# A change to a kernel

A Trainium2 kernel in raw Bass for eight cores. Each change is traced through the code before it is run; then its result is given, and at the end why.

## The inputs

From the reference program:

~~~python
D_MODEL = 1024
BATCH = 8
SEQ = 2048
DEPTH = 4
FOX_HEAD_DIM = 64
FOX_WIDTH = D_MODEL // 2
N_FOX_HEADS = FOX_WIDTH // FOX_HEAD_DIM
CONV_WIDTH = D_MODEL // 2
CONV_KERNEL = 3
N_MEM_HEADS = 4
MEM_HEAD_DIM = 128
MEM_WIDTH = N_MEM_HEADS * MEM_HEAD_DIM
MEM_TOKENS = 256
D_FF = -(-(8 * D_MODEL) // (3 * 256)) * 256
Q_BLOCK = 128
EPS = 1e-6
IN_SPLITS = (FOX_WIDTH, FOX_WIDTH, FOX_WIDTH, N_FOX_HEADS, CONV_WIDTH, CONV_WIDTH, CONV_WIDTH, D_MODEL, D_MODEL)
IN_WIDTH = sum(IN_SPLITS)
kernel_name = "fox_shortconv_gated_hybrid"
def setup_inputs(seed: int = 0) -> dict:
    key = jax.random.key(seed)
    ks = jax.random.split(key, 24)
    L, D = DEPTH, D_MODEL
    def w(k, shape, fan_in):
        return jax.random.normal(k, shape, jnp.float32) * (fan_in ** -0.5)
    def gain(k, shape):
        return 1.0 + 0.05 * jax.random.normal(k, shape, jnp.float32)
    return {
        "x": jax.random.normal(ks[0], (BATCH, SEQ, D), jnp.float32),
        "mem": jax.random.normal(ks[1], (BATCH, MEM_TOKENS, D), jnp.float32),
        "norm_mix": gain(ks[2], (L, D)),
        "w_in": w(ks[3], (L, D, IN_WIDTH), D),
        "b_f": 2.0 + 0.5 * jax.random.normal(ks[4], (L, N_FOX_HEADS), jnp.float32),
        "q_gain": gain(ks[5], (L, FOX_HEAD_DIM)),
        "k_gain": gain(ks[6], (L, FOX_HEAD_DIM)),
        "conv_w": w(ks[7], (L, CONV_KERNEL, CONV_WIDTH), CONV_KERNEL),
        "w_up_a": w(ks[8], (L, FOX_WIDTH, D), FOX_WIDTH),
        "w_up_b": w(ks[9], (L, CONV_WIDTH, D), CONV_WIDTH),
        "w_o": w(ks[10], (L, D, D), 2 * D),
        "norm_mem_q": gain(ks[11], (L, D)),
        "norm_mem_kv": gain(ks[12], (L, D)),
        "w_cq": w(ks[13], (L, D, MEM_WIDTH), D),
        "w_ckv": w(ks[14], (L, D, 2 * MEM_WIDTH), D),
        "cq_gain": gain(ks[15], (L, MEM_HEAD_DIM)),
        "ck_gain": gain(ks[16], (L, MEM_HEAD_DIM)),
        "w_co": w(ks[17], (L, MEM_WIDTH, D), MEM_WIDTH),
        "norm_ffn": gain(ks[18], (L, D)),
        "w_gu": w(ks[19], (L, D, 2 * D_FF), D),
        "w_down": w(ks[20], (L, D_FF, D), D_FF),
    }
~~~

## The kernel

This version passes the check below. Parts that the changes do not touch are left out, as marked.

~~~python
import numpy as np
import ml_dtypes
from contextlib import ExitStack
import concourse.bass as bass
import concourse.mybir as mybir
from concourse.bass_utils import run_bass_kernel_spmd
F32 = mybir.dt.float32
BF16 = mybir.dt.bfloat16
AF = mybir.ActivationFunctionType
ALU = mybir.AluOpType
D = 1024
T = 2048
DEPTH = 4
NB = 8
MEMT = 256
DFF = 2816
NCH = DFF // 128
EPS = 1e-6
NEG = -30000.0
ENGS = ("pe", "act", "dve", "pool", "sp")
class Res:
    __slots__ = ("w", "r", "tw", "tr", "live")
    def __init__(self):
        self.w = None
        self.r = {}
        self.tw = 0.0
        self.tr = 0.0
        self.live = None
class Op:
    __slots__ = ("eng", "fn", "deps", "signal", "dma_sem", "val", "clock")
    def __init__(self, eng, fn, dma_sem):
        self.eng = eng
        self.fn = fn
        self.deps = []
        self.signal = False
        self.dma_sem = dma_sem
        self.val = None
        self.clock = None
    def key(self):
        return self.dma_sem if self.dma_sem is not None else self.eng
class Sched:
    def __init__(self):
        self.all = []
        self.dma_keys = []
        self.last_dma = {}
        self.dma_eng = {}
# ... lines 47 to 77 left out
    def emit(self, nc, es, final_waits=()):
# ... lines 79 to 111 left out
        for e in ENGS:
            sems[e] = es.enter_context(nc.semaphore("sem_" + e))
        for k in self.dma_keys:
            sems[k] = es.enter_context(nc.semaphore("dsem_" + k))
# ... lines 116 to 123 left out
        block = es.enter_context(nc.Block())
        engobj = {"pe": "tensor", "act": "scalar", "dve": "vector", "pool": "gpsimd", "sp": "sync"}
        def make(e):
            def body(eng):
                for o, picked in plan[e]:
# ... lines 129 to 133 left out
                    elif o.signal:
                        ins.then_inc(sems[e], 1)
                if e == "sp":
                    for d in final_waits:
                        eng.wait_ge(sems[d.key()], real[id(d)])
            return body
        for e in ENGS:
            getattr(block, engobj[e])(make(e))
class Tile:
    __slots__ = ("ap", "lo", "hi", "rs", "name")
    def __init__(self, ap, lo, hi, name):
        self.ap = ap
        self.lo = lo
        self.hi = hi
        self.rs = lo + hi
        self.name = name
class Pool:
    def __init__(self, items):
        self.free = list(items)
    def get(self):
        best = min(self.free, key=lambda t: max(max(r.tw, r.tr) for r in t.rs))
        self.free.remove(best)
        return best
    def put(self, t):
        self.free.append(t)
    def t_avail(self):
        return min(max(max(r.tw, r.tr) for r in t.rs) for t in self.free)
class U:
    __slots__ = ("eng", "ev", "rd", "take", "space")
    def __init__(self, eng, ev=(), rd=(), take=(), space=()):
        self.eng = eng
        self.ev = ev
        self.rd = rd
        self.take = take
        self.space = space
class Thread:
    __slots__ = ("gen", "prio", "u", "name", "group", "slack")
    def __init__(self, gen, prio, name, group, slack):
        self.group = group
        self.slack = slack
        self.gen = gen
        self.prio = prio
        self.name = name
        self.u = None
def flat(xs):
    out = []
    for x in xs:
        if isinstance(x, Res):
            out.append(x)
        elif isinstance(x, Tile):
            out.extend(x.rs)
        else:
            out.extend(flat(x))
    return out
def _host_consts():
    cb = np.zeros((128, 14 * 128), np.float32)
    cb[:, 0:128] = np.eye(128)
    s = np.arange(128)[:, None]
    t = np.arange(128)[None, :]
    cb[:, 128:256] = np.where(s <= t, 0.0, NEG)
    cb[:64, 256:320] = 1.0 / 64
    cb[64:, 320:384] = 1.0 / 64
    cb[:, 384:512] = 1.0 / 128
    cb[:, 512:640] = 1.0 / 1024
    cb[:, 640:768] = 1.0
    for h in range(8):
        base = 64 if h % 2 == 0 else 0
        q0 = 768 + (h // 2) * 128 + base
        k0 = 768 + (4 + h // 2) * 128 + base
        for j, r in enumerate((h, 32 + h, 64 + h)):
            cb[r, q0 + j] = -1.0
            cb[r, k0 + 3 + j] = 1.0
        for j in range(3):
            cb[96, q0 + 3 + j] = 1.0
            cb[96, k0 + j] = 1.0
    return cb.astype(ml_dtypes.bfloat16)
PV_GMIX, PV_GMQ, PV_GMKV, PV_GFFN = 0, 32, 64, 96
PV_QG, PV_KG, PV_CQG, PV_CKG = 128, 132, 136, 140
PV_CONV = 144
PV_BF = 192
PV_N = 196
def _host_pvec(inp):
    pv = np.zeros((128, PV_N), np.float32)
    p = np.arange(128)
    for l in range(DEPTH):
        for k in range(8):
            pv[:, PV_GMIX + l * 8 + k] = inp["norm_mix"][l, k * 128 + p]
            pv[:, PV_GMQ + l * 8 + k] = inp["norm_mem_q"][l, k * 128 + p]
            pv[:, PV_GMKV + l * 8 + k] = inp["norm_mem_kv"][l, k * 128 + p]
            pv[:, PV_GFFN + l * 8 + k] = inp["norm_ffn"][l, k * 128 + p]
        pv[:, PV_QG + l] = inp["q_gain"][l, p % 64]
        pv[:, PV_KG + l] = inp["k_gain"][l, p % 64]
        pv[:, PV_CQG + l] = inp["cq_gain"][l, p]
        pv[:, PV_CKG + l] = inp["ck_gain"][l, p]
        for i in range(3):
            for c in range(4):
                pv[:, PV_CONV + (l * 3 + i) * 4 + c] = inp["conv_w"][l, i, c * 128 + p]
        for base in (0, 32, 64):
            pv[base:base + 8, PV_BF + l] = inp["b_f"][l]
    return pv
P_Q, P_K, P_V, P_Z, P_GB, P_GC, P_GA, P_GBM = 0, 4, 8, 12, 16, 20, 24, 32
P_UP, P_WO, P_CQ, P_CK, P_CV, P_CO = 40, 48, 56, 60, 64, 68
P_G, P_U, P_DN = 72, 94, 116
P_N = 140
PARTS = ((0, 7), (7, 7), (14, 8))
def _host_weights(inp):
    wp = np.zeros((DEPTH, P_N, 128, 8, 128), np.float32)
    wf = np.zeros((DEPTH, 128, 8, 96), np.float32)
    def put(l, p, w, k0=0):
        k = w.shape[0] // 128
        n = w.shape[1] // 128
        wp[l, p:p + n, :, k0:k0 + k, :] = w.reshape(k, 128, n, 128).transpose(2, 1, 0, 3)
    for l in range(DEPTH):
        wi = inp["w_in"][l]
        put(l, P_Q, wi[:, 0:512])
        put(l, P_K, wi[:, 512:1024])
        put(l, P_V, wi[:, 1024:1536])
        put(l, P_Z, wi[:, 1544:2056])
        put(l, P_GB, wi[:, 2056:2568])
        put(l, P_GC, wi[:, 2568:3080])
        put(l, P_GA, wi[:, 3080:4104])
        put(l, P_GBM, wi[:, 4104:5128])
        put(l, P_UP, inp["w_up_a"][l])
        put(l, P_UP, inp["w_up_b"][l], 4)
        put(l, P_WO, inp["w_o"][l])
        put(l, P_CQ, inp["w_cq"][l])
        put(l, P_CK, inp["w_ckv"][l])
        co = inp["w_co"][l].reshape(4, 128, 4, 2, 128)
        wp[l, P_CO:P_CO + 4] = co.transpose(2, 1, 3, 0, 4).reshape(4, 128, 8, 128)
        put(l, P_G, inp["w_gu"][l][:, :DFF])
        put(l, P_U, inp["w_gu"][l][:, DFF:])
        for i, (c0, n) in enumerate(PARTS):
            put(l, P_DN + 8 * i, inp["w_down"][l][c0 * 128:(c0 + n) * 128])
        fw = wi[:, 1536:1544].reshape(8, 128, 8).transpose(1, 0, 2)
        for base in (0, 32, 64):
            wf[l, :, :, base:base + 8] = fw
    return wp.reshape(DEPTH, P_N, 128, 1024), wf.reshape(DEPTH, 128, 768)
B_KV = 0
NKV = 8
KVB = 3584
B_MG = 0
B_CO = 16384
B_QM = 24576
B_Q = 28672
NQ = 3
B_AO = B_Q + NQ * 2048
B_XT = B_AO + 8192
B_KM = B_XT + 4096
B_VM = B_KM + 2048
B_AT = B_VM + 2048
NAT = 16
B_WS = B_AT + NAT * 1024
NWS = 6
B_WF = B_WS + NWS * 2048
NWF = 4
RB_BYTES = B_WF + NWF * 2048
GR = 512
FFN_US = 226.0
MIX_US = (290.0, 345.0)
PACE = 0.85
NS = 2.0
KV_AT = (2, 3, 4, 5)
def build(nl=DEPTH):
    nc = bass.Bass("TRN2", target_bir_lowering=False)
    x_d = nc.dram_tensor("x", [128, 4, 8, 512], F32, kind="ExternalInput").ap()
    mem_d = nc.dram_tensor("mem", [128, 4, 512], F32, kind="ExternalInput").ap()
    cbf_d = nc.dram_tensor("cbf", [128, 14 * 128], BF16, kind="ExternalInput").ap()
    pv_d = nc.dram_tensor("pvec", [128, PV_N], F32, kind="ExternalInput").ap()
    wp_d = nc.dram_tensor("wp", [DEPTH, P_N, 128, 1024], F32, kind="ExternalInput").ap()
    wf_d = nc.dram_tensor("wf", [DEPTH, 128, 768], F32, kind="ExternalInput").ap()
    out_d = nc.dram_tensor("out", [128, 4, 8, 512], F32, kind="ExternalOutput").ap()
    mn_d = nc.dram_tensor("memn", [128, 4, 512], F32).ap()
    kv_d = nc.dram_tensor("kvs", [4, 2, 128, KVB // 2], BF16).ap()
    es = ExitStack()
    with es:
        def sb(name, shape, dt):
            return es.enter_context(nc.sbuf_tensor(name, shape, dt))
        hT = sb("hT", [128, 4, 8, 512], F32)
        uT = sb("uT", [128, 4, 8, 512], BF16)
        RB = sb("RB", [128, RB_BYTES // 2], BF16)
        cbf = sb("cbf_s", [128, 14 * 128], BF16)
        pv = sb("pv_s", [128, PV_N], F32)
        pv2 = sb("pv2_s", [128, 16], F32)
        wfr = sb("wfr", [128, 8, 96], BF16)
        sm_t = sb("small", [128, 16], F32)
        cc_t = sb("ccar", [128, 8], F32)
        sq_t = [sb(f"sq{i}", [128, 512], BF16) for i in range(3)]
        f32_t = [sb(f"f32_{i}", [128, 514], F32) for i in range(6)]
        pt_t = [sb(f"pt{i}", [128, 512], BF16) for i in range(4)]
        ps_t = [es.enter_context(nc.psum_tensor(f"ps{i}", [128, 512], F32)) for i in range(8)]
        S = Sched()
        clk = {e: 0.0 for e in ENGS}
        def one(t, name):
            return Tile(t, [Res()], [Res()], name)
        banks = Pool([Tile(t, [Res()], [], f"ps{i}") for i, t in enumerate(ps_t)])
        sqp = Pool([one(t, f"sq{i}") for i, t in enumerate(sq_t)])
        f32p = Pool([one(t, f"f32_{i}") for i, t in enumerate(f32_t)])
        ptp = Pool([one(t, f"pt{i}") for i, t in enumerate(pt_t)])
        grl = [Res() for _ in range(RB_BYTES // GR)]
        grh = [Res() for _ in range(RB_BYTES // GR)]
        H = [[one(hT[:, tb, k, :], f"h{k}_{tb}") for tb in range(4)] for k in range(8)]
        UT = [[one(uT[:, tb, k, :], f"u{k}_{tb}") for tb in range(4)] for k in range(8)]
        r_const, r_pv2, r_wfr, r_carry, r_mn = Res(), Res(), Res(), Res(), [Res() for _ in range(4)]
        r_cc = [Res() for _ in range(4)]
        r_kvd = [[Res() for _ in range(2)] for _ in range(4)]
        IDENT = cbf[:, 0:128]
        MASKB = cbf[:, 128:256]
        BD64 = cbf[:, 256:384]
        ONES128 = cbf[:, 384:512]
        ONESD = cbf[:, 512:640]
        ONE1 = cbf[:, 640:768]
        EPSC = pv2[:, 12:13]
        def pcol(c):
            return pv[:, c:c + 1]
        fired = set()
        threads = []
        def fire(*name):
            fired.add(name)
        cur = [None]
        spent = {}
        def spawn(gen, prio, name="", group=None, slack=0.06):
            was = cur[0]
            th = Thread(gen, prio, name, group if group is not None else was.group if was else None, slack)
            step(th)
            cur[0] = was
        def step(th):
            cur[0] = th
            try:
                th.u = next(th.gen)
                if th not in threads:
                    threads.append(th)
            except StopIteration:
                if th in threads:
                    threads.remove(th)
        def prio(th):
# ... lines 369 to 374 left out
            return 0.5 if done < PACE * lead else th.prio
        def room(off, n):
            return all(r.live is None for r in grl[off // GR:(off + n) // GR])
        def start_of(u):
            t = clk["pe"] if u.eng == "pe" else 0.0
            for x in flat(u.rd() if callable(u.rd) else u.rd):
                t = max(t, x.tw)
            for p, n in u.take:
                t = max(t, p.t_avail())
            return t
        def may(u):
# ... lines 386 to 388 left out
            for p, n in u.take:
                if len(p.free) < n:
                    return False
            for off, n in u.space:
                if not room(off, n):
                    return False
            return True
        def run():
            while threads:
# ... lines 398 to 413 left out
                step(pick)
        def tile(off, nbytes, name, shape=None, dt=None):
            g = slice(off // GR, (off + nbytes + GR - 1) // GR)
            t = Tile(None, grl[g], grh[g], name)
            for r in t.rs:
                assert r.live is None, (name, r.live)
                r.live = name
            ap = RB[:, off // 2:(off + nbytes) // 2]
            t.ap = ap
            return t
        def drop(t):
            for r in t.rs:
                assert r.live == t.name, (t.name, r.live)
                r.live = None
# ... lines 428 to 442 left out
        LAT = {"pe": 0.25, "act": 0.1, "dve": 0.1, "pool": 0.1, "sp": 0.1}
        def A(eng, meth, reads, writes, n=512, **kw):
            rs, ws = flat(reads), flat(writes)
            t = clk[eng]
            for r in rs:
                t = max(t, r.tw)
            for w in ws:
                t = max(t, w.tw if eng != "pe" else 0.0, w.tr)
            o = S.op(eng, (meth, kw), reads=rs, writes=ws)
            end = t + span_of(eng, meth, n, kw)
            if eng == "pe" and cur[0] is not None and cur[0].group is not None:
                g = cur[0].group
                spent[g] = spent.get(g, 0.0) + span_of(eng, meth, n, kw)
            clk[eng] = end
            for r in rs:
                r.tr = max(r.tr, end)
            for w in ws:
                w.tw = end + LAT[eng]
                w.tr = 0.0
            return o
        def DMA(eng, key, reads, writes, mb=0.5, **kw):
            rs, ws = flat(reads), flat(writes)
            t = clk[eng]
            for r in rs:
                t = max(t, r.tw)
            for w in ws:
                t = max(t, w.tw, w.tr)
            o = S.op(eng, ("dma_start", kw), reads=rs, writes=ws, dma_sem=key)
            clk[eng] = t + 0.9
            clk["dma"] = max(clk.get("dma", 0.0), t) + mb * 5.0
            for r in rs:
                r.tr = max(r.tr, clk["dma"] + 2.0)
            for w in ws:
                w.tw = clk["dma"] + 2.0
                w.tr = 0.0
            return o
        def mm(bank, out, lhsT, rhs, start, stop, reads, n=512):
            A("pe", "matmul", reads, [bank], n=n, out=out, lhsT=lhsT, rhs=rhs, start=start, stop=stop)
        def proj(bank, w, wap, acts, nk):
            for k in range(nk):
                mm(bank, bank.ap[:, :], wap(k), acts[k].ap, k == 0, k == nk - 1, [w, acts[k]])
        def ln_exp(src, reads, dst, scale, bias=None, p=slice(0, 128), n=512):
            kw = {} if bias is None else {"bias": bias}
            rd = reads if bias is None else list(reads) + [r_pv2]
            A("act", "activation", rd, [dst], n=n, out=dst.ap[p, 0:n], in_=src, func=AF.Ln, **({"scale": 1.0} if bias is not None else {}), **kw)
            A("act", "activation", [dst], [dst], n=n, out=dst.ap[p, 0:n], in_=dst.ap[p, 0:n], func=AF.Exp, scale=scale)
        slots = {}
        def load(key, p, off, nb=2048):
            t = tile(off, nb, f"w{key}_{p}")
            DMA("pool", f"w{off}", [], [t], mb=0.4 * nb / 2048, out=t.ap, in_=wp_d[key[0], p][:, 0:nb // 2])
            t.ap = t.ap.rearrange("p (k c) -> p k c", c=128)
            slots[key, p] = t
            fire("w", key, p)
        def W(key, p):
            t = slots[key, p]
            return t, (lambda k: t.ap[:, k, :])
        def unload(key, p):
            drop(slots.pop((key, p)))
        def ring(seq, base, n):
            for i, (key, p, nb) in enumerate(seq):
                off = base + (i % n) * 2048
                yield U("pool", space=[(off, 2048)])
                load(key, p, off, nb)
# ... lines 506 to 518 left out
        def ffn_pieces():
            out = []
            for part, (c0, n) in enumerate(PARTS):
                out += [("gu", part, c) for c in range(c0 + (1 if part else 0), c0 + n)]
                if part < 2:
                    out.append(("gu", part + 1, PARTS[part + 1][0]))
                out += [("dn", part, m) for m in range(8)]
            return out
        def ffn_panels(key):
            seq = []
            for what, part, i in ffn_pieces():
                if what == "gu":
                    seq += [(key, P_G + i, 2048), (key, P_U + i, 2048)]
                else:
                    seq.append((key, P_DN + 8 * part + i, PARTS[part][1] * 256))
            return seq
        def norm_T(l, tb, gbase, ev, name):
            bank = None
            for k in range(8):
# ... lines 538 to 542 left out
                yield U("pe", rd=[sq])
                mm(bank, bank.ap[:, :], ONESD, sq.ap[:, :], k == 0, k == 7, [sq, r_const])
                sqp.put(sq)
            yield U("act", rd=[bank], take=[(f32p, 1)])
            rstd = f32p.get()
            ln_exp(bank.ap[:, :], [bank], rstd, -0.5, bias=EPSC)
            banks.put(bank)
            for k in range(8):
                yield U("dve", rd=[rstd])
                t = UT[k][tb]
                A("dve", "scalar_tensor_tensor", [H[k][tb], rstd, r_const], [t],
                  out=t.ap, in0=H[k][tb].ap, scalar=pcol(gbase + k), in1=rstd.ap[:, 0:512], op0=ALU.mult, op1=ALU.mult)
            f32p.put(rstd)
            fire(name, l, tb)
        def sigmoid(bank, t):
            A("act", "activation", [bank], [t], out=t.ap[:, 0:512], in_=bank.ap[:, :], func=AF.Exp, scale=-1.0)
            A("act", "activation", [t, r_pv2], [t], out=t.ap[:, 0:512], in_=t.ap[:, 0:512], func=AF.Ln, bias=pv2[:, 13:14], scale=1.0)
            A("act", "activation", [t], [t], out=t.ap[:, 0:512], in_=t.ap[:, 0:512], func=AF.Exp, scale=-1.0)
        def resid(bank, m, tb):
            A("dve", "tensor_tensor", [bank, H[m][tb]], [H[m][tb]], out=H[m][tb].ap, in0=bank.ap[:, :], in1=H[m][tb].ap, op=ALU.add)
            banks.put(bank)
        class Blocks:
            def __init__(self):
                self.held = set()
            @property
            def free(self):
                return [b for b in range(NKV) if b not in self.held and room(B_KV + b * KVB, KVB)]
            def when(self, b):
                g = slice((B_KV + b * KVB) // GR, (B_KV + (b + 1) * KVB) // GR)
                return max(max(r.tw, r.tr) for r in grl[g] + grh[g])
            def get(self):
                b = min(self.free, key=self.when)
                self.held.add(b)
                return b
            def t_avail(self):
                return min(self.when(b) for b in self.free)
        kvb = Blocks()
        ct = {}
        kt, qt, vt, ao, co, mg = {}, {}, {}, {}, {}, {}
        nq = [0]
        def f_path(key, tb, first):
            l = key[0]
            u = [UT[k][tb] for k in range(8)]
            if first:
                yield U("pool", space=[(B_XT, 2048)])
                if key[1] == 0:
                    DMA("pool", "wf", [], [r_wfr], mb=0.3, out=wfr[:, :, :], in_=wf_d[l])
                for b in range(2):
                    ct[b] = tile(B_XT + b * 1024, 1024, f"ct{key}_{b}")
                    A("dve", "memset", [], [ct[b].hi], ap=ct[b].ap[64:128, :], constant=1.0)
            yield U("pe", ev=[("u1", l, tb)] + ([] if first else [("ct", l, tb - 1)]), rd=u + [r_wfr], take=[(banks, 1), (f32p, 2)])
            fb, t, cf = banks.get(), f32p.get(), f32p.get()
            for k in range(8):
                mm(fb, fb.ap[0:96, :], wfr[:, k, :], u[k].ap, k == 0, k == 7, [r_wfr, u[k]])
            A("act", "activation", [fb, r_pv2], [t], out=t.ap[0:96, 0:512], in_=fb.ap[0:96, :], func=AF.Exp, bias=pv2[0:96, 8 + l:9 + l], scale=-1.0)
            A("act", "activation", [t, r_pv2], [t], out=t.ap[0:96, 0:512], in_=t.ap[0:96, 0:512], func=AF.Ln, bias=pv2[0:96, 13:14], scale=1.0)
            banks.put(fb)
            init = 0.0 if tb == 0 else sm_t[0:96, tb - 1:tb]
            c = ct[tb % 2]
            A("dve", "tensor_tensor_scan", [t, r_carry], [cf], out=cf.ap[0:96, 0:512], data0=t.ap[0:96, 0:512], data1=t.ap[0:96, 0:512],
              initial=init, op0=ALU.add, op1=ALU.max)
            A("dve", "tensor_copy", [cf], [r_carry], n=1, out=sm_t[0:96, tb:tb + 1], in_=cf.ap[0:96, 511:512])
            for p in (96, 64, 32):
                A("dve", "tensor_copy", [cf], [c], n=260, out=c.ap[0:p, :], in_=cf.ap[0:p, 0:512])
                if p > 32:
                    A("dve", "tensor_tensor", [cf, c], [cf], out=cf.ap[0:p, 0:512], in0=cf.ap[0:p, 0:512], in1=c.ap[0:p, :], op=ALU.subtract)
            f32p.put(t)
            f32p.put(cf)
            fire("ct", l, tb)
        def block(key, pr, tb):
            b = kvb.get()
            off = B_KV + b * KVB
            kt[key, pr, tb] = [tile(off + hh * 1024, 1024, f"k{key}_{pr}_{hh}_{tb}") for hh in range(2)]
            vt[key, pr, tb] = tile(off + 2048, 1536, f"v{key}_{pr}_{tb}")
            kvb.held.discard(b)
            return RB[:, off // 2:(off + KVB) // 2]
        def qkv(key, pr, tb):
            l = key[0]
            wk, wka = W(key, P_K + pr)
            wq, wqa = W(key, P_Q + pr)
            wv, wva = W(key, P_V + pr)
            u = [UT[k][tb] for k in range(8)]
            qs = nq[0] % NQ
            nq[0] += 1
            st = {}
            def part_a(which, w, wa, sq):
                pb = banks.get()
                proj(pb, w, wa, u, 8)
                A("act", "activation", [pb], [sq], out=sq.ap[:, :], in_=pb.ap[:, :], func=AF.Square)
                st[which] = (pb, sq)
            def part_b(which, gcol, tiles):
                pb, sq = st[which]
                msb, rstd = banks.get(), f32p.get()
                mm(msb, msb.ap[:, :], BD64, sq.ap[:, :], True, True, [sq, r_const])
                ln_exp(msb.ap[:, :], [msb], rstd, -0.5, bias=EPSC)
                for hh, t in enumerate(tiles):
                    p = slice(64 * hh, 64 * hh + 64)
                    A("dve", "scalar_tensor_tensor", [pb, rstd, r_const, r_pv2], [t.hi if hh else t.lo],
                      out=t.ap[p, :], in0=pb.ap[p, :], scalar=gcol[p, :], in1=rstd.ap[p, 0:512], op0=ALU.mult, op1=ALU.mult)
                for x in (pb, msb):
                    banks.put(x)
                sqp.put(sq)
                f32p.put(rstd)
            def aug(base, tiles):
                ab = banks.get()
                sel = cbf[:, base + pr * 128: base + (pr + 1) * 128]
                mm(ab, ab.ap[:, :], sel, ct[tb % 2].ap, True, True, [ct[tb % 2], r_const])
                for hh, t in enumerate(tiles):
                    p = slice(0, 64) if hh else slice(64, 128)
                    A("dve", "tensor_copy", [ab], [t.lo if hh else t.hi], out=t.ap[p, :], in_=ab.ap[p, :])
                banks.put(ab)
            yield U("pe", ev=[("u1", l, tb)], rd=u + [wk], take=[(banks, 1), (sqp, 2)])
            sqs = sqp.get(), sqp.get()
            part_a("k", wk, wka, sqs[0])
            yield U("pe", rd=[wq], take=[(banks, 1)])
            part_a("q", wq, wqa, sqs[1])
            yield U("pe", rd=[st["k"][1]], take=[(banks, 1), (f32p, 1), (kvb, 1)])
            whole = block(key, pr, tb)
            part_b("k", pcol(PV_KG + l), kt[key, pr, tb])
            qoff = B_Q + qs * 2048
            yield U("pe", rd=[st["q"][1]], take=[(banks, 1), (f32p, 1)], space=[(qoff, 2048)])
            qt[key, pr, tb] = [tile(qoff + hh * 1024, 1024, f"q{key}_{pr}_{hh}_{tb}") for hh in range(2)]
            part_b("q", pv2[:, l:l + 1], qt[key, pr, tb])
            yield U("pe", rd=[wv], take=[(banks, 1)])
            v = vt[key, pr, tb]
            v3 = v.ap.rearrange("p (i c) -> p i c", c=192)
            vb = banks.get()
            for ii in range(4):
                for k in range(8):
                    mm(vb, vb.ap[:, ii * 128:(ii + 1) * 128], u[k].ap[:, ii * 128:(ii + 1) * 128], wva(k), k == 0, k == 7, [wv, u[k]], n=128)
            vb3 = vb.ap[:, :].rearrange("p (a b) -> p a b", b=128)
            A("pool", "memset", [], [v], n=130, ap=v3[:, :, 64:128], constant=1.0)
            A("dve", "tensor_copy", [vb], [v], n=256, out=v3[:, :, 0:64], in_=vb3[:, :, 0:64])
            A("dve", "tensor_copy", [vb], [v], n=256, out=v3[:, :, 128:192], in_=vb3[:, :, 64:128])
            banks.put(vb)
            yield U("pe", ev=[("ct", l, tb)], rd=[ct[tb % 2]], take=[(banks, 1)])
            aug(768, qt[key, pr, tb])
            yield U("pe", rd=[ct[tb % 2]], take=[(banks, 1)])
            aug(1280, kt[key, pr, tb])
            fire("qkv", key, pr, tb)
            if tb < 2:
                DMA("sp", f"ks{pr}{tb}", kt[key, pr, tb] + [v], [r_kvd[pr][tb]], mb=0.4, out=kv_d[pr, tb], in_=whole)
        def qkv_all(key, after):
            l, hf = key
            for pr in range(4):
                if hf:
                    for tb in range(2):
                        yield U("sp", ev=after, take=[(kvb, 1)])
                        whole = block(key, pr, tb)
                        DMA("sp", f"kr{pr}{tb}", [r_kvd[pr][tb]], kt[key, pr, tb] + [vt[key, pr, tb]], mb=0.4, out=whole, in_=kv_d[pr, tb])
                        fire("qkv", key, pr, tb)
                for tb in (2 * hf, 2 * hf + 1):
                    yield U("pe", ev=after + [("w", key, P_K + pr), ("w", key, P_Q + pr), ("w", key, P_V + pr)])
                    yield from qkv(key, pr, tb)
                for p in (P_K, P_Q, P_V):
                    unload(key, p + pr)
            for b in range(2):
                drop(ct[b])
            fire("qkv", key)
        def att_s(key, queue):
            l, hf = key
            for pr in range(4):
                for j in (2 * hf, 2 * hf + 1):
                    for hh in range(2):
                        for i in range(4 * j + 4):
                            yield U("pe", ev=[("qkv", key, pr, j), ("qkv", key, pr, i // 4)], rd=lambda: [kt[key, pr, i // 4][hh], qt[key, pr, j][hh]], take=[(banks, 1), (ptp, 1)])
                            k_, q_ = kt[key, pr, i // 4][hh], qt[key, pr, j][hh]
                            r = i - 4 * j
                            c0 = 128 * max(r, 0)
                            n = 512 - c0
                            sbk, pt = banks.get(), ptp.get()
                            ii = (i % 4) * 128
                            mm(sbk, sbk.ap[:, 0:n], k_.ap[:, ii:ii + 128], q_.ap[:, c0:512], True, r < 0, [k_, q_], n=n)
                            if r >= 0:
                                mm(sbk, sbk.ap[:, 0:128], IDENT, MASKB, False, True, [r_const], n=128)
                            A("act", "activation", [sbk], [pt], n=n, out=pt.ap[:, 0:n], in_=sbk.ap[:, 0:n], func=AF.Exp)
                            banks.put(sbk)
                            queue.append((pr, j, hh, i, c0, n, pt))
                            fire("s", key, pr, j, hh, i)
                        drop(qt[key, pr, j][hh])
                for tb in range(2 * hf + 2):
                    for t in kt[key, pr, tb]:
                        drop(t)
        def att_pv(key, queue):
            l, hf = key
            for pr in range(4):
                for j in (2 * hf, 2 * hf + 1):
                    for hh in range(2):
                        ob = None
                        last = 4 * j + 3
                        vlo = 64 * hh
                        for i in range(last + 1):
                            ev = [("s", key, pr, j, hh, i)]
                            yield U("pe", ev=ev, rd=lambda: [queue[0][6]], take=[(banks, 1)] if ob is None else [])
                            _, _, _, _, c0, n, pt = queue.pop(0)
                            if ob is None:
                                ob = banks.get()
                            v = vt[key, pr, i // 4]
                            va = v.ap.rearrange("p (i c) -> p i c", c=192)[:, i % 4, vlo:vlo + 128]
                            mm(ob, ob.ap[:, c0:512], va, pt.ap[:, 0:n], i == 0, i == last, [pt, v], n=n)
                            ptp.put(pt)
                        spawn(att_fin(key, pr, j, hh, ob), 0, "fin")
                for tb in range(2 * hf + 2):
                    drop(vt[key, pr, tb])
            fire("att", key)
        def att_fin(key, pr, j, hh, ob):
            olo, dlo = (64, 0) if hh else (0, 64)
            off = B_AO + pr * 2048 + (j % 2) * 1024
            yield U("act", rd=[ob], take=[(f32p, 1)], space=[] if hh else [(off, 1024)])
            rec = f32p.get()
            ln_exp(ob.ap[dlo:dlo + 64, :], [ob], rec, -1.0, p=slice(dlo, dlo + 64))
            if hh == 0:
                ao[key, pr, j] = tile(off, 1024, f"ao{key}_{pr}_{j}")
            t = ao[key, pr, j]
            A("dve", "tensor_tensor", [ob, rec], [t.hi if hh else t.lo], out=t.ap[olo:olo + 64, :], in0=ob.ap[olo:olo + 64, :],
              in1=rec.ap[dlo:dlo + 64, 0:512], op=ALU.mult)
            banks.put(ob)
            f32p.put(rec)
            if hh:
                fire("ao", key, pr, j)
        def conv(key):
            l, hf = key
            for c in range(4):
                wev = [("w", key, p + c) for p in (P_GC, P_Z, P_GB)]
                w0, w1, w2 = (pcol(PV_CONV + (l * 3 + i) * 4 + c) for i in range(3))
                for tb in (2 * hf, 2 * hf + 1):
# ... lines 769 to 776 left out
                    if tb == 0:
                        A("dve", "memset", [], [x], n=2, ap=x.ap[:, 0:2], constant=0.0)
                    else:
                        A("dve", "tensor_copy", [r_cc[c]], [x], n=2, out=x.ap[:, 0:2], in_=cc_t[:, 2 * c:2 * c + 2])
# ... lines 781 to 944 left out
            def __init__(self, n):
                self.free = list(range(n))
            def get(self):
                return self.free.pop(0)
            def put(self, x):
                self.free.append(x)
            def t_avail(self):
                return 0.0
# ... lines 953 to 999 left out
        def mem_half(key):
            l, hf = key
            tbs = (2 * hf, 2 * hf + 1)
            yield U("pe", ev=[("wo", key), ("u2", l, tbs[0])], space=[(B_AO, 8192), (B_QM, 4096)])
            om = {tb: [tile(B_AO + (tb % 2) * 4096 + h * 1024, 1024, f"om{key}_{tb}_{h}") for h in range(4)] for tb in tbs}
            for h in range(4):
                for tb in tbs:
                    yield U("pe", ev=[("u2", l, tb), ("w", key, P_CQ + h)])
                    spawn(mem_att(key, tb, h, om[tb]), 2.5, "ma")
            for m in range(8):
                for tb in tbs:
                    yield U("pe", ev=[("om", l, tb, h) for h in range(4)] + [("w", key, P_CO + m // 2)], rd=lambda: om[tb] + [slots[key, P_CO + m // 2]], take=[(banks, 1)])
                    w, wa = W(key, P_CO + m // 2)
                    b = banks.get()
                    proj(b, w, lambda k: wa((m % 2) * 4 + k), om[tb], 4)
                    resid(b, m, tb)
                if m % 2:
                    unload(key, P_CO + m // 2)
            for tb in tbs:
                for t in om[tb]:
                    drop(t)
                fire("h2", l, tb)
            if hf:
                for t in kv["k"] + kv["v"]:
                    drop(t)
            kvb.held -= {6, 7}
            fire("mem", key)
        class Places:
            def __init__(self):
                self.held = set()
            @property
            def free(self):
                return [i for i in range(NAT) if i not in self.held]
            def get(self):
                i = min(self.free, key=lambda i: max(grl[(B_AT + i * 1024) // GR].tr, grl[(B_AT + i * 1024) // GR].tw))
                self.held.add(i)
                return i
            def t_avail(self):
                return min(grl[(B_AT + i * 1024) // GR].tr for i in self.free)
        ats = Places()
        ffs = Slots(2)
        def ffn(key):
            l, hf = key
            tbs = (2 * hf, 2 * hf + 1)
            at = {}
            def gu(c, tb):
                u = [UT[k][tb] for k in range(8)]
                yield U("pe", ev=[("u3", l, tb), ("w", key, P_G + c), ("w", key, P_U + c)], rd=lambda: u + [slots[key, P_G + c], slots[key, P_U + c]],
                        take=[(banks, 1), (f32p, 1), (ats, 1), (ffs, 1)])
                g, sg, place, tok = banks.get(), f32p.get(), ats.get(), ffs.get()
                w, wa = W(key, P_G + c)
                proj(g, w, wa, u, 8)
                sigmoid(g, sg)
                A("dve", "tensor_tensor", [g, sg], [sg], out=sg.ap[:, 0:512], in0=g.ap[:, :], in1=sg.ap[:, 0:512], op=ALU.mult)
                banks.put(g)
                yield U("pe", take=[(banks, 1)])
                b = banks.get()
                w, wa = W(key, P_U + c)
                proj(b, w, wa, u, 8)
                t = tile(B_AT + place * 1024, 1024, f"at{key}_{c}_{tb}")
                at[c, tb] = t, place
                A("dve", "tensor_tensor", [b, sg], [t], out=t.ap, in0=b.ap[:, :], in1=sg.ap[:, 0:512], op=ALU.mult)
                banks.put(b)
                f32p.put(sg)
                ffs.put(tok)
            for what, part, i in ffn_pieces():
                c0, ncp = PARTS[part]
                if what == "gu":
                    for tb in tbs:
                        yield from gu(i, tb)
                    unload(key, P_G + i)
                    unload(key, P_U + i)
                    continue
                p = P_DN + 8 * part + i
                for tb in tbs:
                    xs = [at[c, tb][0] for c in range(c0, c0 + ncp)]
                    yield U("pe", ev=[("w", key, p)], rd=lambda: xs + [slots[key, p]], take=[(banks, 1)])
                    b = banks.get()
                    w, wa = W(key, p)
                    proj(b, w, wa, xs, ncp)
                    resid(b, i, tb)
                unload(key, p)
                if part == 2 and l == nl - 1:
                    for tb in tbs:
                        spawn(store(tb, i), -1, "st")
                if i == 7:
                    for c in range(c0, c0 + ncp):
                        for tb in tbs:
                            t, place = at.pop((c, tb))
                            drop(t)
                            ats.held.discard(place)
            for tb in tbs:
                fire("h3", l, tb)
        stores = {}
        def store(tb, m):
            yield U("sp", rd=[H[m][tb]])
            stores[m] = (DMA("sp", f"o{m}", [H[m][tb]], [], mb=0.25, out=out_d[:, tb, m, :], in_=hT[:, tb, m, :]))
        def mixer(key, before):
            l, hf = key
# ... lines 1099 to 1104 left out
            def fp():
                yield U("pe", ev=after + [("qkv", before)] if before else [])
                for i, tb in enumerate(tbs):
                    yield from f_path(key, tb, i == 0)
            spawn(fp(), 2.5, "f")
# ... lines 1110 to 1115 left out
                spawn(mem_kv(l), 5, "kv")
            spawn(merge(key), 7, "merge")
            spawn(w_o(key), 4, "wo")
            for tb in tbs:
                spawn(norm_T(l, tb, PV_GMQ + l * 8, [("h1", l, tb)], "u2"), -0.6 + 0.1 * tb, "n2", slack=NS)
                spawn(norm_T(l, tb, PV_GFFN + l * 8, [("h2", l, tb)], "u3"), -0.6 + 0.1 * tb, "n3", slack=NS)
            spawn(mem_half(key), 3, "mem")
            spawn(ffn(key), 8, "ffn", group=("ffn", key))
        DMA("act", "cc", [], [r_const], mb=0.2, out=cbf[:, :], in_=cbf_d[:, :])
        DMA("act", "cp", [], [r_pv2], mb=0.05, out=pv[:, :], in_=pv_d[:, :])
        for k in range(0, 8, 2):
            DMA("sp", f"x0_{k}", [], [H[k][0], H[k + 1][0]], mb=0.25, out=hT[:, 0, k:k + 2, :], in_=x_d[:, 0, k:k + 2, :])
        for tb in range(1, 4):
            DMA("sp", f"x{tb}", [], [H[k][tb] for k in range(8)], mb=1.0, out=hT[:, tb, :, :], in_=x_d[:, tb, :, :])
        for tb in range(4):
            fire("h3", -1, tb)
        A("dve", "tensor_scalar", [r_pv2], [r_pv2], n=4, out=pv2[:, 0:4], in0=pv[:, PV_QG:PV_QG + 4], scalar1=0.125, scalar2=None, op0=ALU.mult)
        A("dve", "tensor_scalar", [r_pv2], [r_pv2], n=4, out=pv2[:, 4:8], in0=pv[:, PV_CQG:PV_CQG + 4], scalar1=float(128 ** -0.5), scalar2=None, op0=ALU.mult)
        A("dve", "tensor_scalar", [r_pv2], [r_pv2], n=4, out=pv2[:, 8:12], in0=pv[:, PV_BF:PV_BF + 4], scalar1=-1.0, scalar2=None, op0=ALU.mult)
        A("dve", "memset", [], [r_pv2], n=1, ap=pv2[:, 12:13], constant=EPS)
        A("dve", "memset", [r_const], [r_pv2, r_const], n=1, ap=pv2[:, 13:14], constant=1.0)
        keys = [(l, hf) for l in range(nl) for hf in range(2)]
        spawn(ring([x for key in keys for x in mix_panels(key)], B_WS, NWS), -1, "ring")
        spawn(ring([x for key in keys for x in ffn_panels(key)], B_WF, NWF), -1, "fring")
        spawn(mem_norm(), 5, "mn")
        for i, key in enumerate(keys):
            spawn(mixer(key, keys[i - 1] if i else None), -2, "mixer", group=("mix", key))
        run()
        build.clock = dict(clk)
        S.emit(nc, es, final_waits=[stores[m] for m in range(8)])
    return nc
def make_in_maps(inputs):
    cbf = _host_consts()
    pvec = _host_pvec(inputs)
    wp, wf = _host_weights(inputs)
    x = np.asarray(inputs["x"], dtype=np.float32)
    mem = np.asarray(inputs["mem"], dtype=np.float32)
    maps = []
    for b in range(x.shape[0]):
        xt = x[b].reshape(4, 512, 8, 128).transpose(3, 0, 2, 1)
        mt = mem[b].reshape(MEMT, 8, 128).transpose(2, 1, 0).reshape(128, 4, 512)
        maps.append({"x": np.ascontiguousarray(xt), "mem": np.ascontiguousarray(mt), "cbf": cbf, "pvec": pvec, "wp": wp, "wf": wf})
    return maps
def kernel(**inputs):
    inputs = {k: np.asarray(v) for k, v in inputs.items()}
    nc = build()
    maps = make_in_maps(inputs)
    res = run_bass_kernel_spmd(nc, maps, core_ids=list(range(NB)))
    out = [np.asarray(r["out"], dtype=np.float32).transpose(1, 3, 2, 0).reshape(T, D) for r in res.results]
    return np.stack(out, axis=0)
~~~

## The check

Each version is built for the chip and then run in the instruction-level simulator with its race detector on. The run must end, and the outputs must be finite and agree with the reference within bounds. A version can fail by a data race, a semaphore race, a deadlock, NaN or inf, wrong values, a read of memory that it has not written, or a refusal by the build. The simulator fills memory that was never written with NaN and refuses most reads of bytes that still belong to an earlier tile.

## Change 1, to the kernel above

~~~diff
--- before.py
+++ after.py
@@ -186,7 +186,7 @@
             out.extend(flat(x))
     return out
 def _host_consts():
-    cb = np.zeros((128, 14 * 128), np.float32)
+    cb = np.zeros((128, 6 * 128), np.float32)
     cb[:, 0:128] = np.eye(128)
     s = np.arange(128)[:, None]
     t = np.arange(128)[None, :]
@@ -196,16 +196,6 @@
     cb[:, 384:512] = 1.0 / 128
     cb[:, 512:640] = 1.0 / 1024
     cb[:, 640:768] = 1.0
-    for h in range(8):
-        base = 64 if h % 2 == 0 else 0
-        q0 = 768 + (h // 2) * 128 + base
-        k0 = 768 + (4 + h // 2) * 128 + base
-        for j, r in enumerate((h, 32 + h, 64 + h)):
-            cb[r, q0 + j] = -1.0
-            cb[r, k0 + 3 + j] = 1.0
-        for j in range(3):
-            cb[96, q0 + 3 + j] = 1.0
-            cb[96, k0 + j] = 1.0
     return cb.astype(ml_dtypes.bfloat16)
 PV_GMIX, PV_GMQ, PV_GMKV, PV_GFFN = 0, 32, 64, 96
 PV_QG, PV_KG, PV_CQG, PV_CKG = 128, 132, 136, 140
@@ -297,13 +287,15 @@
     nc = bass.Bass("TRN2", target_bir_lowering=False)
     x_d = nc.dram_tensor("x", [128, 4, 8, 512], F32, kind="ExternalInput").ap()
     mem_d = nc.dram_tensor("mem", [128, 4, 512], F32, kind="ExternalInput").ap()
-    cbf_d = nc.dram_tensor("cbf", [128, 14 * 128], BF16, kind="ExternalInput").ap()
+    cbf_d = nc.dram_tensor("cbf", [128, 6 * 128], BF16, kind="ExternalInput").ap()
     pv_d = nc.dram_tensor("pvec", [128, PV_N], F32, kind="ExternalInput").ap()
     wp_d = nc.dram_tensor("wp", [DEPTH, P_N, 128, 1024], F32, kind="ExternalInput").ap()
     wf_d = nc.dram_tensor("wf", [DEPTH, 128, 768], F32, kind="ExternalInput").ap()
     out_d = nc.dram_tensor("out", [128, 4, 8, 512], F32, kind="ExternalOutput").ap()
     mn_d = nc.dram_tensor("memn", [128, 4, 512], F32).ap()
     kv_d = nc.dram_tensor("kvs", [4, 2, 128, KVB // 2], BF16).ap()
+    one_d = nc.dram_tensor("ones", [8, 8, 3, 512], BF16, kind="ExternalInput").ap()
+    ag_d = nc.dram_tensor("aug", [4, 2, 8, 6, 512], BF16).ap()
     es = ExitStack()
     with es:
         def sb(name, shape, dt):
@@ -311,7 +303,7 @@
         hT = sb("hT", [128, 4, 8, 512], F32)
         uT = sb("uT", [128, 4, 8, 512], BF16)
         RB = sb("RB", [128, RB_BYTES // 2], BF16)
-        cbf = sb("cbf_s", [128, 14 * 128], BF16)
+        cbf = sb("cbf_s", [128, 6 * 128], BF16)
         pv = sb("pv_s", [128, PV_N], F32)
         pv2 = sb("pv2_s", [128, 16], F32)
         wfr = sb("wfr", [128, 8, 96], BF16)
@@ -334,6 +326,7 @@
         H = [[one(hT[:, tb, k, :], f"h{k}_{tb}") for tb in range(4)] for k in range(8)]
         UT = [[one(uT[:, tb, k, :], f"u{k}_{tb}") for tb in range(4)] for k in range(8)]
         r_const, r_pv2, r_wfr, r_carry, r_mn = Res(), Res(), Res(), Res(), [Res() for _ in range(4)]
+        r_ag = [[Res() for _ in range(2)] for _ in range(4)]
         r_cc = [Res() for _ in range(4)]
         r_kvd = [[Res() for _ in range(2)] for _ in range(4)]
         IDENT = cbf[:, 0:128]
@@ -584,12 +577,11 @@
             l = key[0]
             u = [UT[k][tb] for k in range(8)]
             if first:
-                yield U("pool", space=[(B_XT, 2048)])
+                yield U("pool", space=[(B_XT, 4096)])
                 if key[1] == 0:
                     DMA("pool", "wf", [], [r_wfr], mb=0.3, out=wfr[:, :, :], in_=wf_d[l])
                 for b in range(2):
-                    ct[b] = tile(B_XT + b * 1024, 1024, f"ct{key}_{b}")
-                    A("dve", "memset", [], [ct[b].hi], ap=ct[b].ap[64:128, :], constant=1.0)
+                    ct[b] = tile(B_XT + b * 2048, 2048, f"ct{key}_{b}")
             yield U("pe", ev=[("u1", l, tb)] + ([] if first else [("ct", l, tb - 1)]), rd=u + [r_wfr], take=[(banks, 1), (f32p, 2)])
             fb, t, cf = banks.get(), f32p.get(), f32p.get()
             for k in range(8):
@@ -603,11 +595,16 @@
               initial=init, op0=ALU.add, op1=ALU.max)
             A("dve", "tensor_copy", [cf], [r_carry], n=1, out=sm_t[0:96, tb:tb + 1], in_=cf.ap[0:96, 511:512])
             for p in (96, 64, 32):
-                A("dve", "tensor_copy", [cf], [c], n=260, out=c.ap[0:p, :], in_=cf.ap[0:p, 0:512])
+                A("dve", "tensor_copy", [cf], [c], n=260, out=c.ap[0:p, 0:512], in_=cf.ap[0:p, 0:512])
                 if p > 32:
-                    A("dve", "tensor_tensor", [cf, c], [cf], out=cf.ap[0:p, 0:512], in0=cf.ap[0:p, 0:512], in1=c.ap[0:p, :], op=ALU.subtract)
+                    A("dve", "tensor_tensor", [cf, c], [cf], out=cf.ap[0:p, 0:512], in0=cf.ap[0:p, 0:512], in1=c.ap[0:p, 0:512], op=ALU.subtract)
             f32p.put(t)
             f32p.put(cf)
+            A("dve", "tensor_scalar", [c], [c], n=130, out=c.ap[0:96, 512:1024], in0=c.ap[0:96, 0:512], scalar1=-1.0, scalar2=None, op0=ALU.mult)
+            for j in range(3):
+                for kq, lo in ((0, 0), (1, 512)):
+                    DMA("sp", f"aw{kq}{tb}", [c], [r_ag[tb][kq]], mb=0.02, out=ag_d[tb, kq, :, 3 * (1 - kq) + j, :], in_=c.ap[32 * j:32 * j + 8, lo:lo + 512])
+            drop(c)
             fire("ct", l, tb)
         def block(key, pr, tb):
             b = kvb.get()
@@ -615,7 +612,10 @@
             kt[key, pr, tb] = [tile(off + hh * 1024, 1024, f"k{key}_{pr}_{hh}_{tb}") for hh in range(2)]
             vt[key, pr, tb] = tile(off + 2048, 1536, f"v{key}_{pr}_{tb}")
             kvb.held.discard(b)
-            return RB[:, off // 2:(off + KVB) // 2]
+            return off
+        def kv_parts(off, pr, tb):
+            return ((RB[0:70, off // 2:off // 2 + 1024], kv_d[pr, tb][0:70, 0:1024]),
+                    (RB[:, off // 2 + 1024:(off + KVB) // 2], kv_d[pr, tb][:, 1024:KVB // 2]))
         def qkv(key, pr, tb):
             l = key[0]
             wk, wka = W(key, P_K + pr)
@@ -637,31 +637,28 @@
                 ln_exp(msb.ap[:, :], [msb], rstd, -0.5, bias=EPSC)
                 for hh, t in enumerate(tiles):
                     p = slice(64 * hh, 64 * hh + 64)
-                    A("dve", "scalar_tensor_tensor", [pb, rstd, r_const, r_pv2], [t.hi if hh else t.lo],
-                      out=t.ap[p, :], in0=pb.ap[p, :], scalar=gcol[p, :], in1=rstd.ap[p, 0:512], op0=ALU.mult, op1=ALU.mult)
+                    A("dve", "scalar_tensor_tensor", [pb, rstd, r_const, r_pv2], [t.lo],
+                      out=t.ap[0:64, :], in0=pb.ap[p, :], scalar=gcol[p, :], in1=rstd.ap[p, 0:512], op0=ALU.mult, op1=ALU.mult)
                 for x in (pb, msb):
                     banks.put(x)
                 sqp.put(sq)
                 f32p.put(rstd)
-            def aug(base, tiles):
-                ab = banks.get()
-                sel = cbf[:, base + pr * 128: base + (pr + 1) * 128]
-                mm(ab, ab.ap[:, :], sel, ct[tb % 2].ap, True, True, [ct[tb % 2], r_const])
-                for hh, t in enumerate(tiles):
-                    p = slice(0, 64) if hh else slice(64, 128)
-                    A("dve", "tensor_copy", [ab], [t.lo if hh else t.hi], out=t.ap[p, :], in_=ab.ap[p, :])
-                banks.put(ab)
+            def aug(kq, k, tiles, off):
+                to = RB[64:70, off // 2:off // 2 + 1024].rearrange("p (h n) -> p h n", n=512)
+                DMA("sp", k, [r_ag[tb][kq]], [t.hi for t in tiles], mb=0.03, out=to, in_=ag_d[tb, kq, 2 * pr:2 * pr + 2].rearrange("h r n -> r h n"))
             yield U("pe", ev=[("u1", l, tb)], rd=u + [wk], take=[(banks, 1), (sqp, 2)])
             sqs = sqp.get(), sqp.get()
             part_a("k", wk, wka, sqs[0])
             yield U("pe", rd=[wq], take=[(banks, 1)])
             part_a("q", wq, wqa, sqs[1])
-            yield U("pe", rd=[st["k"][1]], take=[(banks, 1), (f32p, 1), (kvb, 1)])
-            whole = block(key, pr, tb)
+            yield U("pe", ev=[("ct", l, tb)], rd=[st["k"][1]], take=[(banks, 1), (f32p, 1), (kvb, 1)])
+            off = block(key, pr, tb)
+            aug(0, f"ak{off}", kt[key, pr, tb], off)
             part_b("k", pcol(PV_KG + l), kt[key, pr, tb])
             qoff = B_Q + qs * 2048
             yield U("pe", rd=[st["q"][1]], take=[(banks, 1), (f32p, 1)], space=[(qoff, 2048)])
             qt[key, pr, tb] = [tile(qoff + hh * 1024, 1024, f"q{key}_{pr}_{hh}_{tb}") for hh in range(2)]
+            aug(1, f"aq{qs}", qt[key, pr, tb], qoff)
             part_b("q", pv2[:, l:l + 1], qt[key, pr, tb])
             yield U("pe", rd=[wv], take=[(banks, 1)])
             v = vt[key, pr, tb]
@@ -675,29 +672,25 @@
             A("dve", "tensor_copy", [vb], [v], n=256, out=v3[:, :, 0:64], in_=vb3[:, :, 0:64])
             A("dve", "tensor_copy", [vb], [v], n=256, out=v3[:, :, 128:192], in_=vb3[:, :, 64:128])
             banks.put(vb)
-            yield U("pe", ev=[("ct", l, tb)], rd=[ct[tb % 2]], take=[(banks, 1)])
-            aug(768, qt[key, pr, tb])
-            yield U("pe", rd=[ct[tb % 2]], take=[(banks, 1)])
-            aug(1280, kt[key, pr, tb])
             fire("qkv", key, pr, tb)
             if tb < 2:
-                DMA("sp", f"ks{pr}{tb}", kt[key, pr, tb] + [v], [r_kvd[pr][tb]], mb=0.4, out=kv_d[pr, tb], in_=whole)
+                for here, there in kv_parts(off, pr, tb):
+                    DMA("sp", f"ks{pr}{tb}", kt[key, pr, tb] + [v], [r_kvd[pr][tb]], mb=0.2, out=there, in_=here)
         def qkv_all(key, after):
             l, hf = key
             for pr in range(4):
                 if hf:
                     for tb in range(2):
                         yield U("sp", ev=after, take=[(kvb, 1)])
-                        whole = block(key, pr, tb)
-                        DMA("sp", f"kr{pr}{tb}", [r_kvd[pr][tb]], kt[key, pr, tb] + [vt[key, pr, tb]], mb=0.4, out=whole, in_=kv_d[pr, tb])
+                        off = block(key, pr, tb)
+                        for here, there in kv_parts(off, pr, tb):
+                            DMA("sp", f"kr{pr}{tb}", [r_kvd[pr][tb]], kt[key, pr, tb] + [vt[key, pr, tb]], mb=0.2, out=here, in_=there)
                         fire("qkv", key, pr, tb)
                 for tb in (2 * hf, 2 * hf + 1):
                     yield U("pe", ev=after + [("w", key, P_K + pr), ("w", key, P_Q + pr), ("w", key, P_V + pr)])
                     yield from qkv(key, pr, tb)
                 for p in (P_K, P_Q, P_V):
                     unload(key, p + pr)
-            for b in range(2):
-                drop(ct[b])
             fire("qkv", key)
         def att_s(key, queue):
             l, hf = key
@@ -712,7 +705,7 @@
                             n = 512 - c0
                             sbk, pt = banks.get(), ptp.get()
                             ii = (i % 4) * 128
-                            mm(sbk, sbk.ap[:, 0:n], k_.ap[:, ii:ii + 128], q_.ap[:, c0:512], True, r < 0, [k_, q_], n=n)
+                            mm(sbk, sbk.ap[:, 0:n], k_.ap[0:70, ii:ii + 128], q_.ap[0:70, c0:512], True, r < 0, [k_, q_], n=n)
                             if r >= 0:
                                 mm(sbk, sbk.ap[:, 0:128], IDENT, MASKB, False, True, [r_const], n=128)
                             A("act", "activation", [sbk], [pt], n=n, out=pt.ap[:, 0:n], in_=sbk.ap[:, 0:n], func=AF.Exp)
@@ -1122,6 +1115,9 @@
             spawn(mem_half(key), 3, "mem")
             spawn(ffn(key), 8, "ffn", group=("ffn", key))
         DMA("act", "cc", [], [r_const], mb=0.2, out=cbf[:, :], in_=cbf_d[:, :])
+        for tb in range(4):
+            for kq in range(2):
+                DMA("sp", "ao", [], [x for y in r_ag for x in y], mb=0.01, out=ag_d[tb, kq][:, 3 * kq:3 * kq + 3, :], in_=one_d[2 * tb + kq])
         DMA("act", "cp", [], [r_pv2], mb=0.05, out=pv[:, :], in_=pv_d[:, :])
         for k in range(0, 8, 2):
             DMA("sp", f"x0_{k}", [], [H[k][0], H[k + 1][0]], mb=0.25, out=hT[:, 0, k:k + 2, :], in_=x_d[:, 0, k:k + 2, :])
@@ -1147,6 +1143,7 @@
 def make_in_maps(inputs):
     cbf = _host_consts()
     pvec = _host_pvec(inputs)
+    ones = np.ones((8, 8, 3, 512), ml_dtypes.bfloat16)
     wp, wf = _host_weights(inputs)
     x = np.asarray(inputs["x"], dtype=np.float32)
     mem = np.asarray(inputs["mem"], dtype=np.float32)
@@ -1154,7 +1151,7 @@
     for b in range(x.shape[0]):
         xt = x[b].reshape(4, 512, 8, 128).transpose(3, 0, 2, 1)
         mt = mem[b].reshape(MEMT, 8, 128).transpose(2, 1, 0).reshape(128, 4, 512)
-        maps.append({"x": np.ascontiguousarray(xt), "mem": np.ascontiguousarray(mt), "cbf": cbf, "pvec": pvec, "wp": wp, "wf": wf})
+        maps.append({"x": np.ascontiguousarray(xt), "mem": np.ascontiguousarray(mt), "cbf": cbf, "ones": ones, "pvec": pvec, "wp": wp, "wf": wf})
     return maps
 def kernel(**inputs):
     inputs = {k: np.asarray(v) for k, v in inputs.items()}
~~~

### Trace

1. The hunks, in order.
 - `_host_consts` and `cbf_d`, `cbf`: 14 column blocks shrink to 6, and the selectors go.
 - `one_d` is a new bf16 input [8,8,3,512]. `ag_d` is new DRAM [4,2,8,6,512]. `r_ag` is 4×2 resources.
 - `f_path`: takes 4096 bytes at `B_XT`, tiles of 2048 bytes, no memset of ones, a negated copy in columns 512:1024, six DMAs `aw{kq}{tb}`, an early `drop(c)`.
 - `block` returns `off`; `kv_parts` splits a block into rows 0:70 of K and all rows of V.
 - `part_b`: both heads land on partitions 0:64 under `t.lo`.
 - `aug` becomes a DMA into partitions 64:70 under `t.hi`, keys `ak{off}` and `aq{qs}`. The `ct` event moves to the K `part_b`.
 - `ks`/`kr`: two DMAs each. The end drop of `ct` goes.
 - `att_s`: contraction over 0:70.
 - Startup: eight `ao` DMAs; the host sends `ones`.

2. Constants. IDENT, MASKB, BD64, ONES128, ONESD and ONE1 end at column 768 = 6·128, so all named slices fit. The selectors at 768 and 1280 were read only by the old `aug`, which is gone from the printed code. SBUF shrinks by 2048 bytes per partition.

3. Does `ag_d` hold the same algebra as the selectors? The old q columns held -1 on parts 0..2 and ones in rows 3..5; k held ones in 0..2 and +1 on the parts in 3..5. Now kq=0 (k) writes `3 * (1 - kq) + j` = 3,4,5 from columns 0:512, which are +c. kq=1 (q) writes rows 0,1,2 from columns 512:1024, which are -c. Ones go to rows `3 * kq:3 * kq + 3`: 0:3 for k and 3:6 for q. The product is -c_t + c_s, as before.

4. Parts: p=96 rounds all rows, p=64 leaves the second part in rows 32:64, p=32 the third in 0:32. The DMA reads `32 * j:32 * j + 8`, heads 0..7 of each part. Negating bf16 is exact. Rows 96:128 of c are unwritten; `c.ap[0:96, ...]` and the DMAs never touch them.

5. Shapes. `ag_d[tb, kq, :, r, :]` is [8,512], and the source is [8,512]. `ao`: [8,3,512] on both sides. `aug`: `to` is [6,2,512], source "h r n -> r h n" [6,2,512]. Partitions come from dim 0 on the SBUF side, with h a step inside the row, which agrees with the Trainium skill's SBUF page on operand partitions. Head hh=1 lies 512 elements on, matching the tile at `off + hh * 1024` bytes. Dtypes agree, so no cast on sp.

6. Are all six rows written before the first read? `ao` lists every `r_ag` in writes, so the first `aw` on `r_ag[tb][kq]` follows the last. The three `aw` of one kq write the same resource and count to 48, and the aug DMA that reads `r_ag[tb][kq]` follows the third. The event `("ct", l, tb)` now precedes `aug(0, ...)`, so the `aw` operations are recorded first. The stale-read suspicion closes there, given that the left-out `S.op` derives dependencies from reads and writes as its arguments state.

7. Next layer: may `aw` overwrite `ag_d` while an aug DMA still reads? The aug DMAs list `r_ag[tb][kq]` in reads, under keys `ak…`/`aq…`. `Res.r` is a dict. If only the last reader per key is kept, an earlier reader of the same key precedes it, because both write the same `t.hi` slot.

8. Semaphores shared in flight. The Trainium skill's DMA page warns that two DMAs on one semaphore can meet a wait early, and that queue order is no completion order. `ks` pairs both write `r_kvd[pr][tb]`, and `kr` pairs both write the same tiles, so a later user waits for the second's count, which includes the first. `ak{off}` and `aq{qs}` repeat only on the same slot, whose PE readers must finish first. `aw` repeats in the next layer only after DVE has rewritten c, itself behind the reads of c.

9. Early `drop(c)`. The tile's live mark clears while `aw` DMAs may still read it. A later `tile` at those bytes uses the same `grl`/`grh` objects, and the DMAs recorded c as read, so the next writer waits. Keys run tb=2hf and 2hf+1, so `ct[0]` and `ct[1]` are each dropped once, and removing the end drop matches. 2·2048 bytes end at B_KM exactly.

10. `part_b`, hh=1: PSUM input, `rstd` and gain at partition 64, output at 0. The two SBUF inputs start in one quadrant, so the VectorE hang clause is not met; at most one tensor is in PSUM. The same-lane question: `att_fin` similarly reads `ob` at olo and writes `rec` from dlo, so shifted starts appear in the passing code; the Trainium skill's held rule describes outputs in other quadrants as legal but held.

11. `att_s`: K=70 on partitions 0:70, rows 0:64 from `part_b` and 64:70 from aug, or all 70 from `kr`. `k_`, `q_` carry lo and hi, so the matmul waits for both writers. Rows 70:128 hold stale bytes but are never read: `kv_parts` also stops at 70. V is 768 columns, 1024:1792, with its three column bands filled before `ks`.

12. Deadlock over slots? `qkv` now waits for `ct` holding two banks and two of three sq tiles. `f_path` needs one bank and two f32 tiles, no sq; `norm_T` uses one sq at a time, and one remains. `f_path` also needs all of `B_XT`; its user `mem_kv` is left out, as are `mem_norm`, `mix_panels` and part of `mixer`. A holder of `B_XT` that needs two sq tiles, or weights queued behind this `qkv`, would close a cycle; nothing printed shows one. Emitted operations depend only on earlier ones, so the engines add no cycle.

13. Semaphore number: eight `aw`, up to eight `ak`, three `aq` and one `ao` are at most 20 more; the printed keys stay below the 256 on the core, of which some are reserved.

14. No fault is established. The riskiest new access is the aug DMA read of `ag_d`, closed by `[r_ag[tb][kq]]` in its reads and the moved `("ct", l, tb)` event. The residual risk is a slot deadlock through the unseen users of `B_XT`. The forecast is a pass.

Verdict before the run: it passes the check (chance of passing: 77 in 100).

### Result

The version passed the check. It also gave the right result on a Trainium2 chip.

## Why change 1 passed

A near version failed with a semaphore race:

~~~text
SemaphoreRace: SP (I-48153) waits for semaphore $106 dsem_ao >= 16, which can be met by SP (I-48133) (incremented it to 16) and also by SP (I-48140) (incremented it to 128): on hardware the wait may pass after either.
~~~

From that version to this one:

~~~diff
--- before.py
+++ after.py
@@ -1118,5 +1118,5 @@
         for tb in range(4):
             for kq in range(2):
-                DMA("sp", "ao", [], [r_ag[tb][kq]], mb=0.01, out=ag_d[tb, kq][:, 3 * kq:3 * kq + 3, :], in_=one_d[2 * tb + kq])
+                DMA("sp", "ao", [], [x for y in r_ag for x in y], mb=0.01, out=ag_d[tb, kq][:, 3 * kq:3 * kq + 3, :], in_=one_d[2 * tb + kq])
         DMA("act", "cp", [], [r_pv2], mb=0.05, out=pv[:, :], in_=pv_d[:, :])
         for k in range(0, 8, 2):
~~~

The easiest place to break is the run of eight startup DMAs, all issued from `sp` under the one key `"ao"`, so on one semaphore. Each adds 16, up to 128. The Trainium skill's DMA page says DMAs from one issuer do not complete in order, and that two in flight on one semaphore can let a wait pass early.

The line that holds is `DMA("sp", "ao", [], [x for y in r_ag for x in y], ...)`. Every one of the eight names all eight resources as written, so the last of the eight is the last writer of every `r_ag`, and the first `aw` waits for its count, 128. That count takes all eight DMAs, so it can be met in only one way.

The near version listed only `[r_ag[tb][kq]]`. The eight then shared no resource, nothing ordered them, and a wait could be for an intermediate count. Its message says so: the wait `dsem_ao >= 16` could be met by I-48133 or by I-48140, which raised the count to 128. The waiting SP instruction is likely the first `aw` DMA on `r_ag[0][0]`; the message does not name it.

The `aw`, `ks` and `kr` keys are reused too, but their DMAs share `r_ag[tb][kq]`, `r_kvd[pr][tb]` or the same tiles, so in the same way a later wait is for the last one's count.

The trace in hindsight. The forecast was right. Step 6 decided it: "`ao` lists every `r_ag` in writes, so the first `aw` on `r_ag[tb][kq]` follows the last". Step 8 applied the early-wait rule to `ks`, `kr`, `ak`, `aq` and `aw`, but did not name `ao` there; step 6 covers it. Step 10's support is loose: the shift in `att_fin` is that its `tensor_tensor` reads `rec` at dlo and writes the tile at olo, and the held rule compares an output's quadrant with the previous output's, not with the inputs'. Step 6 rested on the left-out `S.op`, step 7 on a guess about `Res.r`, step 12 on unseen `B_XT` users. The result settles that the build and run end without deadlock; the chip run gave the right result too. Step 14 named the `ag_d` read rather than the shared `ao` semaphore as riskiest, though its closing line is sound.

To carry over. When a change issues several DMAs on one semaphore, check for each wait that every increment it does not count is ordered after the wait or after the increments it counts, or that it waits for the total, as here, where a written resource shared by all makes the last DMA the one waited for; queue order alone does not make an intermediate count mean a particular DMA.
